# A change to a kernel

A Trainium2 kernel in raw Bass. Each change is traced through the code before it is run; then its result is given, and at the end why.

## The inputs

From the reference program:

~~~python
D_MODEL = 1024
BATCH = 1
SEQ = 1024
DEPTH = 2
DEC_BATCH = 8
DEC_SEQ = 8
PAST_LEN = 256
PAGE_SIZE = 128
MI_HEADS = 4
MI_DQK = 64
MI_DV = 128
MI_CHUNK = 64
GD_HEADS = 4
GD_DK = 128
GD_DV = 128
GD_CONV = 4
GD_CHUNK = 64
NSA_HEADS = 8
NSA_KV_HEADS = 2
HEAD_DIM = 64
CMP_BLOCK = 32
CMP_STRIDE = CMP_BLOCK // 2
CMP_HIDDEN = 256
SEL_BLOCK = 64
SEL_TOPN = 16
WINDOW = 512
FORCE_SCORE = 1e4
FOX_HEADS = 8
Q_BLOCK = 128
N_BUCKETS = 32
MAX_DISTANCE = 128
D_FF = 4 * D_MODEL
EPS = 1e-6
NEG_BIG = -1e30
N_EVEN = (DEPTH + 1) // 2
N_ODD = DEPTH // 2
MI_QKW = MI_HEADS * MI_DQK
MI_VW = MI_HEADS * MI_DV
GD_KW = GD_HEADS * GD_DK
GD_VW = GD_HEADS * GD_DV
GD_CONV_CH = 2 * GD_KW + GD_VW
EVEN_SPLITS = (MI_QKW, MI_QKW, MI_VW, MI_VW, MI_HEADS, MI_HEADS,
               GD_KW, GD_KW, GD_VW, GD_VW, GD_HEADS, GD_HEADS)
EVEN_MIX = MI_VW + GD_VW
NSA_KVW = NSA_KV_HEADS * HEAD_DIM
ODD_MIX = (NSA_HEADS + FOX_HEADS) * HEAD_DIM
kernel_name = 'hybrid_mlstm_gdn_nsa_fox_step'
~~~

The reference program's inputs, by name, type and shape:

~~~text
x_prompt: float32 [1, 1024, 1024]
x_sample: float32 [8, 8, 1024]
state_mlstm_c: float32 [1, 8, 4, 64, 128]
state_mlstm_n: float32 [1, 8, 4, 64]
state_mlstm_m: float32 [1, 8, 4]
state_gdn_s: float32 [1, 8, 4, 128, 128]
state_gdn_conv: float32 [1, 8, 3, 1536]
cache_nsa_kv: float32 [1, 20, 128, 4, 2, 64]
state_nsa_win: float32 [1, 8, 256, 2, 2, 64]
cache_fox_kv: float32 [1, 20, 128, 2, 8, 64]
cache_fox_logf: float32 [1, 20, 128, 8]
page_table: int32 [8, 2]
norm_mix: float32 [2, 1024]
norm_mlp: float32 [2, 1024]
norm_final: float32 [1024]
w_up: float32 [2, 1024, 4096]
w_down: float32 [2, 4096, 1024]
w_in_even: float32 [1, 1024, 3600]
w_out_even: float32 [1, 1024, 1024]
mi_b_i: float32 [1, 4]
mi_b_f: float32 [1, 4]
mi_norm: float32 [1, 512]
gd_conv_w: float32 [1, 4, 1536]
gd_a_log: float32 [1, 4]
gd_dt_bias: float32 [1, 4]
gd_norm: float32 [1, 128]
w_in_odd: float32 [1, 1024, 2848]
w_out_odd: float32 [1, 1024, 1024]
nsa_cmp_pos: float32 [1, 2, 32, 64]
nsa_cmp_w1: float32 [1, 2, 2048, 256]
nsa_cmp_w2: float32 [1, 2, 256, 64]
fox_b_f: float32 [1, 8]
rel_bias: float32 [32, 8]
~~~

## The kernel

This version passes the check below. Parts that the changes do not touch are left out, as marked.

~~~python
from contextlib import ExitStack, contextmanager
import numpy as np
import concourse.bass as bass
from concourse import mybir
F32 = mybir.dt.float32
F32R = mybir.dt.float32r
I32 = mybir.dt.int32
ALU = mybir.AluOpType
ACT = mybir.ActivationFunctionType
AX = mybir.AxisListType.X
P = 128
DM = 1024
# ... lines 13 to 19 left out
NC = NPROMPT // P
# ... lines 21 to 42 left out
        self.nc, self.values, self.found = nc, values, {}
# ... lines 44 to 96 left out
    total = len(tiles)
# ... lines 98 to 100 left out
        pe_, act_, dve_ = s["pe"], s["act"], s["dve"]
# ... lines 102 to 105 left out
        def need(e, who, name):
            e.wait_ge(on[who].sem, on[who].at(name))
# ... lines 108 to 262 left out
                    V.reciprocal(r, r).then_inc(dve_.sem, dve_.mark("rstd"))
                    need(dve, "dve", "rstd")
                    lows = lows[4:]
                V.tensor_tensor(norm["diag"], norm["ident"][:].unsqueeze(1).to_broadcast([P, NC + 1, P]),
                                r.unsqueeze(2).to_broadcast([P, NC + 1, P]), ALU.mult).then_inc(dve_.sem, dve_.mark("diag"))
# ... lines 268 to 299 left out
    gcol, ident, gains = gcols[:, 0], C["ident"], state[0:40, 3072:3072 + P]
# ... lines 301 to 361 left out
                        .then_inc(pool_.sem, pool_.mark(("low", i)))
                    pool.wait_ge(pool_.sem, pool_.at(("low", i)))
# ... lines 364 to 368 left out
                def step(name, ins):
                    ins.then_inc(act_.sem, act_.mark(name))
# ... lines 371 to 389 left out
                def step(name, ins):
                    ins.then_inc(dve_.sem, dve_.mark(name))
# ... lines 392 to 399 left out
                def lower(i):
                    dve.wait_ge(act_.sem, act_.at(("high", i, 1)))
                    step(("low", i), V.tensor_tensor(r32(xT[:, 4:8, wide(i)]), xT[:, 4:8, wide(i)], r32(hn[:, 4:8, wide(i)]), ALU.subtract))
# ... lines 403 to 421 left out
def mlstm(pr, I, O, C, Z, GC, RT, G, gam, blocks, bufs, ps):
    nc = pr.nc
    room = Arena(*bufs)
    order = [NC] + list(range(NC))
# ... lines 426 to 458 left out
    with pr.stage("mlstm", steps=["pe", "act", "dve", "pool"], sems=["sel", "sel0", "masks", "later", "state", "blocks", "gam", "gate", "st"]) as (block, s):
        pe_, act_, dve_, pool_ = s["pe"], s["act"], s["dve"], s["pool"]
# ... lines 461 to 500 left out
            def need(st, name):
                pe.wait_ge(st.sem, st.at(name))
# ... lines 503 to 607 left out
        def _(act):
            A = nc.scalar
            def need(st, name):
                act.wait_ge(st.sem, st.at(name))
            def step(name, ins):
                ins.then_inc(act_.sem, act_.mark(name))
# ... lines 614 to 628 left out
            def squares(i):
                k, r = order.index(i), token_rows(i)
                need(dve_, ("num", i))
                need(dve_, "clear")
                for h in hs4:
                    if h or k:
                        need(act_, ("junk", k, h - 1) if h else ("ssq", order[k - 1]))
                    ins = A.activation(junk[0:r], num[0:r, k, h, :], ACT.Square, accum_out=ssq[0:r, k, h:h + 1])
                    step(("junk", k, h) if h < 3 else ("ssq", i), ins)
# ... lines 638 to 663 left out
            def need(st, name):
                pool.wait_ge(st.sem, st.at(name))
            def step(name, ins):
                ins.then_inc(pool_.sem, pool_.mark(name))
                pool.wait_ge(pool_.sem, pool_.at(name))
# ... lines 669 to 687 left out
                step(("low", k), E.tensor_tensor(r32(Z[:, 4:8, w]), Z[:, 4:8, w], r32(Z[:, 0:4, w]), ALU.subtract))
# ... lines 689 to 691 left out
            def step(name, ins):
                ins.then_inc(dve_.sem, dve_.mark(name))
            def need(st, name):
                dve.wait_ge(st.sem, st.at(name))
# ... lines 696 to 824 left out
def deltanet(pr, I, O, C, Z, GC, RT, beta_rows, G, gam, W, following, bufs, ps):
# ... lines 826 to 837 left out
    S, kd = (t[:, 0:1024].rearrange("p (a h t) -> p a h t", a=2, h=4) for t in sample2)
# ... lines 839 to 849 left out
    V = [half_columns(blocks[:, 1024:1536]), half_columns(inv[0][:, 4:8].rearrange("p i h t -> p (i h t)"))]
# ... lines 851 to 858 left out
    late = Arena(rings)
    x, xt = late([P, 2, 4, P]), late([P, 2, 4, P])
    late = Arena(blocks)
    mm = late([P, 2, 2, 4, P])
    kb = late([P, 2, 4, P])
    late = Arena(sample)
    t1, nwt, vn, junk = late([P, 4, P]), late([P, 4, P]), late([P, 4, P]), late([P, P])
# ... lines 866 to 874 left out
    order = [NC] + list(range(NC))
# ... lines 876 to 901 left out
    with pr.stage("delta", steps=["pe", "act", "dve", "pool"], sems=["state", "beta", "low", "lower", "inverse"] + [f"x{i}" for i in range(NC)] + ["out", "last", "gate0", "gate1"] + FIRST) as (block, s):
        pe_, act_, dve_, pool_ = s["pe"], s["act"], s["dve"], s["pool"]
        @block.sync
        def _(sp):
# ... lines 906 to 909 left out
            def blocks_out(i):
                sp.wait_ge(dve_.sem, dve_.at(("mt", i)))
                for b in range(4):
                    w = slice(32 * b, 32 * b + 32)
                    sp.dma_start(LOW[i // 4][:, i % 4, w, :].rearrange("h p t -> p h t"), mt[w, i, :, w]).then_inc(s["low"], 16)
            def blocks_in(g):
                sp.wait_ge(s["low"], 16 * 16 * (g + 1))
                for u in (0, 1):
                    sp.dma_start(U[g][64 * u:64 * u + 64], LOW[g].rearrange("h c (b s) t -> (h c b) s t", s=32)).then_inc(s["lower"], 16)
# ... lines 919 to 943 left out
            for k in range(NC + 1):
# ... lines 945 to 951 left out
                    sp.wait_ge(dve_.sem, dve_.at(("S", NC - 1)))
                    sp.dma_start(O["p_gdn_s"][0, 0].rearrange("h k v -> k h v"), S[:, NC % 2]).then_inc(s["last"], 16)
                i = order[k]
                sp.dma_start(gate[:, k % 2, :, 0:token_rows(i)], G[4:8, :, cols(i)].rearrange("h p t -> p h t")).then_inc(s[f"gate{k % 2}"], 16)
            sp.wait_ge(s["last"], 16)
        @block.tensor
        def _(pe):
            def need(st, name):
                pe.wait_ge(st.sem, st.at(name))
# ... lines 961 to 1095 left out
            for i in range(NC):
                more = i + 1 < NC
# ... lines 1098 to 1128 left out
            def need(st, name):
                act.wait_ge(st.sem, st.at(name))
            def step(name, ins):
                ins.then_inc(act_.sem, act_.mark(name))
# ... lines 1133 to 1227 left out
        def _(pool):
            G_ = nc.gpsimd
            def need(st, name):
                pool.wait_ge(st.sem, st.at(name))
            def step(name, ins):
                ins.then_inc(pool_.sem, pool_.mark(name))
                pool.wait_ge(pool_.sem, pool_.at(name))
# ... lines 1235 to 1264 left out
            def low(k):
                w = wide(order[k])
                need(act_, ("high", k))
                step(("low", k), G_.tensor_tensor(r32(Z[:, 16:20, w]), Z[:, 16:20, w], r32(Z[:, 8:12, w]), ALU.subtract))
# ... lines 1269 to 1290 left out
        def _(dve):
            V_ = nc.vector
            def step(name, ins):
                ins.then_inc(dve_.sem, dve_.mark(name))
            def need(st, name):
                dve.wait_ge(st.sem, st.at(name))
# ... lines 1297 to 1306 left out
            def prepare(i):
# ... lines 1308 to 1317 left out
                M, A = (mts[0:r], ats[0:r]) if i == NC else (mt[:, i], at[:, i])
# ... lines 1319 to 1324 left out
            def strengths(g):
                dve.wait_ge(s["lower"], 32 * (g + 1))
# ... lines 1327 to 1374 left out
                step(("t1", i, l), V_.tensor_tensor(t1, T1, spread(GC[:, i, 64:68], P), ALU.mult))
# ... lines 1376 to 1409 left out
            for i in range(NC):
                more = i + 1 < NC
# ... lines 1412 to 1415 left out
                    step(("S", i), V_.tensor_copy(S[:, 1], SU))
# ... lines 1417 to 1441 left out
def layer0_products(pr, I, O, C, hn, low, Z, zg, GC, RT, row, rstd, W, conv_state, gate_tile, G, beta_rows, saved, room, ps):
# ... lines 1443 to 1450 left out
    Q = quarter
# ... lines 1452 to 1463 left out
    total = 29
# ... lines 1465 to 1470 left out
    order = []
# ... lines 1472 to 1476 left out
    with pr.stage("products", steps=["pe", "act", "dve", "pool"],
                  sems=["w0", "w1", "high", "split", "small", "keep", "saved", "beta", "st", "G0", "G1"]) as (block, s):
        pe_, act_, dve_, pool_ = s["pe"], s["act"], s["dve"], s["pool"]
# ... lines 1480 to 1483 left out
        diag = GC
        @block.sync
        def _(sp):
# ... lines 1487 to 1496 left out
            for q, n in ((0, "mi_b_i"), (1, "mi_b_f"), (3, "gd_dt_bias")):
                sp.dma_start(bias[Q[q], :], I[n].rearrange("a h -> h a")).then_inc(s["small"], 16)
# ... lines 1499 to 1504 left out
            for g in range(3, total):
# ... lines 1506 to 1518 left out
                if g >= 25:
                    n = g - 25
                    sp.wait_ge(act_.sem, act_.at(("gate", n)))
                    sp.dma_start(G[n], gt[n % 2]).then_inc(s[f"G{n % 2}"], 16)
            for n in range(4, 8):
                sp.wait_ge(act_.sem, act_.at(("gate", n)))
                sp.dma_start(G[n], gt[n % 2]).then_inc(s[f"G{n % 2}"], 16)
            sp.wait_ge(s["st"], 16 * 8)
            for n in (0, 1):
                sp.wait_ge(s[f"G{n}"], 16 * 4)
# ... lines 1529 to 1531 left out
            def step(name, ins):
                ins.then_inc(pool_.sem, pool_.mark(name))
                pool.wait_ge(pool_.sem, pool_.at(name))
# ... lines 1535 to 1546 left out
        def _(pe):
            claimed = []
            def need(st, name):
                pe.wait_ge(st.sem, st.at(name))
# ... lines 1551 to 1557 left out
            def product(g):
                acc = claim(("product", g))
# ... lines 1560 to 1584 left out
            def spread(j):
                acc = claim(("spread", j))
# ... lines 1587 to 1621 left out
            def step(name, ins):
                ins.then_inc(act_.sem, act_.mark(name))
            def need(st, name):
                act.wait_ge(st.sem, st.at(name))
# ... lines 1626 to 1675 left out
        def _(dve):
            V = nc.vector
            def step(name, ins):
                ins.then_inc(dve_.sem, dve_.mark(name))
            def need(st, name):
                dve.wait_ge(st.sem, st.at(name))
# ... lines 1682 to 1684 left out
            step("diag", V.tensor_tensor(diag[:], C["ident"][:].unsqueeze(1).to_broadcast([P, NC + 1, P]), rstd.unsqueeze(2).to_broadcast([P, NC + 1, P]), ALU.mult))
# ... lines 1686 to 1739 left out
                step("t3", V.tensor_tensor(R["t3"], R["t3"], R["mp"], ALU.add))
# ... lines 1741 to 1749 left out
            def scale_rows(g):
                what = ("product", g)
                acc, dst = view[what], Z[:, 8 + conv_of[g] if g in conv_of else mlstm_of[g], :]
# ... lines 1753 to 1758 left out
            for g in range(total):
                what = ("product", g)
                need(pe_, what)
                acc = view[what]
# ... lines 1763 to 1771 left out
                elif g in gate_of:
                    n = gate_of[g]
                    if n >= 2:
                        dve.wait_ge(s[f"G{n % 2}"], 16 * (n // 2))
# ... lines 1776 to 1826 left out
def residual_tiles(ws, x, xT, first, total=None, squares=None, high=None, low=None, gcols=None, rounded=True, need={}):
    tiles = []
    for n in range(8):
        def steps_for(t, n=n):
# ... lines 1831 to 1839 left out
            def sum_up(e, acc):
                return e.tensor_tensor(total[:, cut], total[:, cut], squares(n)[:, cut], ALU.add)
            def lower(e, acc):
                return e.scalar_tensor_tensor(out=r32(low[:, n, cut]), in0=xT[:, n, cut], scalar=gcols[:, n:n + 1], in1=r32(high[:, n, cut]),
                                              op0=ALU.mult, op1=ALU.subtract)
# ... lines 1845 to 1858 left out
        tiles.append(dict(w=ws(n), x=x, steps=steps, release=0, need=need if n == 0 else {}, size=len(steps) // 3 if parts else 0))
    return tiles
def mlp_fourteen(pr, I, layer, ps, W, wslots, rawn, hid, xT, x, u, row, gx, norm, ending, saved=None):
# ... lines 1862 to 1867 left out
    hw, qw, hid0 = TOK // 2, TOK // 4, 12 * (TOK // 2)
    G = DFF // (2 * P)
    Q = G // 2
    total, squares, high, low, gcols, rounded = (ending.get(n) for n in ("total", "squares", "high", "low", "gcols", "rounded"))
# ... lines 1872 to 1885 stand in the diff
            r, c = quads[m]
            k0 = TP * (k + 4 * r) + hw * c
            return flats[:, k0:k0 + hw]
        k0 = hw * (4 * extras[m] + k)
        return extra_flats[:, k0:k0 + hw]
# ... lines 1891 to 1916 left out
    def acc(i):
        return ps[:, 1024 * i:1024 * (i + 1)].rearrange("p (c n) -> p c n", n=512)[:, :, 0:qw]
# ... lines 1919 to 1937 stand in the diff
    with pr.stage(f"mlp{layer}", steps=["pe", "act", "dve", "pool"],
                  sems=["second", "w0", "w1"] + stores + [f"op{m}{b}" for m in order for b in (0, 1)] + [f"stored{y}" for y in range(8)]) as (block_, s_):
        pe_, act_, dve_, pool_ = s_["pe"], s_["act"], s_["dve"], s_["pool"]
        @block_.sync
        def _(sp):
            def need(st, name):
                sp.wait_ge(st.sem, st.at(name))
            def load_weights(s):
                q, p = (s - G) // 2, (s - G) % 2
                for x in (0, 1):
                    for y in (0, 1):
                        to = block(s, 10 * x + y + 11)
                        if s < G:
                            to = to.rearrange("p (k m) -> p k m", k=4)
                            src = weight_rows(dict(w=wu[512 * y:512 * (y + 1), 256 * s + P * x:256 * s + P * (x + 1)]))
                        else:
                            to = to.rearrange("p (k m) -> p k m", k=2)
                            src = wd[512 * q:512 * (q + 1), 512 * x + 256 * p:512 * x + 256 * (p + 1)].rearrange("(k j p) m -> j p k m", k=2, j=2)[y]
                        sp.dma_start(to, src).then_inc(s_[f"w{s % 2}"], 16)
            def store(g, m):
                name = parked[m]
                need(*{"1": (act_, ("square", g, "h11")), "2": (act_, ("square", g, "h21")), "3": (act_, ("square", g, "h22")),
                       "5": (dve_, ("t1", g)), "6": (dve_, ("t2", g)), "7": (dve_, ("t3", g)), "4": (dve_, ("t4", g))}[m])
                sp.dma_start(hid[g, stored_as[m]], park(name, g)).then_inc(s_[parked_sem(name, g)[0]], 16)
            def load_operand(q, m):
                if q < 2:
                    need(pe_, ("M", top, m))
                else:
                    need(pe_, ("N", 2 * (q - 2) + 1, m, 1))
                for g in (2 * q, 2 * q + 1):
                    sem, value = parked_sem(parked[m], g)
                    sp.wait_ge(s_[sem], value)
                sp.dma_start(pair(m, q % 2)[1], hid[2 * q:2 * q + 2, stored_as[m]].rearrange("g p n -> p g n")).then_inc(s_[f"op{m}{q % 2}"], 16)
            sp.dma_start(second, weight_rows(dict(w=wu[:, P:2 * P]))).then_inc(s_["second"], 16)
# ... lines 1972 to 1996 stand in the diff
                q, p = d // 2, d % 2
                again = p == 1 and q + 2 < Q
                for m in "1563" if again else "":
                    load_operand(q + 2, m)
                if d + 2 < 2 * Q:
# ... lines 2002 to 2013 left out
        def _(pe):
            def need(st, name):
                pe.wait_ge(st.sem, st.at(name))
# ... lines 2017 to 2033 left out
            for k in range(KT):
                if lows:
                    need(dve_, ("norm_low", k))
# ... lines 2037 to 2043 stand in the diff
            done(m, "spread")
            need(pool_, "second_low")
# ... lines 2046 to 2053 left out
            def up(s, m):
# ... lines 2055 to 2066 left out
                for k in range(4):
                    if s == 1 and m in "5674":
                        need(pool_ if m == "5" else dve_, ("x_low", m, k))
                    for a, b in HALVES:
                        mm = product(up_acc(s, m), w[a][:, k], operand(m, k)[b], start=(m in "152" and k == 0 and (a, b) == HALVES[0]),
                                     stop=(k == 3 and (a, b) == HALVES[-1]))
# ... lines 2073 to 2082 stand in the diff
                if p == 0:
                    need(dve_, ("operand_low", q, m))
                w = [slot((G + d, m), half).rearrange("p (k n) -> p k n", k=2) for half in (0, 1)]
# ... lines 2086 to 2097 left out
        def freed(st_wait, job):
# ... lines 2099 to 2103 left out
            st_wait(pe_, ("M", s, m) if s < G else ("N", s - G, m, 1))
# ... lines 2105 to 2108 left out
        def _(act):
            A = nc.scalar
            def need(st, name):
                act.wait_ge(st.sem, st.at(name))
            def step(name, ins):
                ins.then_inc(act_.sem, act_.mark(name))
            def high_of(job):
                s, m = job
                if m in "567" or m == "3":
                    need(pool_, ({"5": "s1", "6": "s2", "7": "s3", "3": "s4"}[m], s))
                else:
                    weights_here(act, s)
                if m not in "53":
                    freed(need, job)
                step(("high", job), A.activation(r32(slot(job, 0)), source(job), ACT.Copy))
            def x_high(m, k):
                hi, lo = operand(m, k)
                need(dve_, ("x", m, k))
                step(("x_high", m, k), A.activation(r32(hi), lo, ACT.Copy))
# ... lines 2128 to 2130 left out
                step(("square", g, name), A.activation(t, t, ACT.Square))
            def first(s, m):
                name = {"1": "h11", "5": "h22", "6": "h12"}[m]
# ... lines 2134 to 2140 stand in the diff
                act.wait_ge(s_[f"op{m}{q % 2}"], 16 * (q // 2 + 1))
                step(("operand_high", q, m), A.activation(r32(hi), lo, ACT.Copy))
            for k in range(4):
                step(("plain", k), A.activation(operand("5", k)[1], xT[:, k, 0:hw], ACT.Copy, scale=gx[:, k:k + 1]))
            need(dve_, "mean")
# ... lines 2146 to 2151 stand in the diff
            step("row8", A.activation(norm["row"][:, 0:NPROMPT], row8, ACT.Copy))
            step("row", A.activation(norm["row"][:, NPROMPT:TP], row_end, ACT.Copy))
            high_of(jobs[0])
            for k in range(4):
                x_high("6", k)
# ... lines 2157 to 2167 stand in the diff
                if s < G and m in "156":
                    first(s, m)
                if j + 4 < len(jobs):
                    high_of(jobs[j + 4])
# ... lines 2172 to 2183 left out
        def _(pool):
            V = nc.gpsimd
            def need(st, name):
                pool.wait_ge(st.sem, st.at(name))
            def step(name, ins):
                ins.then_inc(pool_.sem, pool_.mark(name))
            def s1(s):
                weights_here(pool, s)
                freed(need, (s, "5"))
# ... lines 2193 to 2202 stand in the diff
                need(pool_, ("s2", s))
                step(("s4", s), V.tensor_tensor(slot((s, "3"), 1), block(s, 12), block(s, 11), ALU.subtract))
            def low_of(job):
                need(act_, ("high", job))
                step(("low", job), V.tensor_tensor(r32(slot(job, 1)), source(job), r32(slot(job, 0)), ALU.subtract))
            def x_low(m, k):
                hi, lo = operand(m, k)
                need(act_, ("x_high", m, k))
                need(dve_, ("x", "6", k))
                step(("x_low", m, k), V.tensor_tensor(r32(lo), lo, r32(hi), ALU.subtract))
# ... lines 2213 to 2230 stand in the diff
                y = [z for z in down if z[1] == t].index((n, t))
                before = [z for z in down if z[1] == t][y - 1]
                if before[0]:
                    need(pool_, ("sum_up",) + before)
                else:
                    need(act_, ("squared", 0, t))
                step(("sum_up", n, t), V.tensor_tensor(total[:, c], total[:, c], squares(n)[:, c], ALU.add))
        @block_.vector
        def _(dve):
            V = nc.vector
            def need(st, name):
                dve.wait_ge(st.sem, st.at(name))
            def step(name, ins):
                ins.then_inc(dve_.sem, dve_.mark(name))
# ... lines 2245 to 2248 left out
            def x_sum(m, k):
                kk, t, other = {"5": (k, 1, "5"), "6": (k + 4, 1, "5"), "4": (k + 4, 0, "6"), "7": (k, 0, "6")}[m]
                if m == "5":
                    need(act_, ("plain", k))
                else:
                    need(dve_, ("x", other, k))
                step(("x", m, k), V.scalar_tensor_tensor(out=operand(m, k)[1], in0=xT[:, kk, hw * t:hw * t + hw], scalar=gx[:, kk:kk + 1],
                                                         in1=operand(other, k)[1], op0=ALU.mult, op1=ALU.subtract))
            def x_low(m, k):
                hi, lo = operand(m, k)
                need(act_, ("x_high", m, k))
                if m == "6":
                    need(dve_, ("x", "7", k))
                    need(dve_, ("x", "4", k))
                step(("x_low", m, k), V.tensor_tensor(r32(lo), lo, r32(hi), ALU.subtract))
            def hidden(g, name, src):
                t = 1 if name in ("h12", "h22") else 0
                step(("hidden", g, name), V.scalar_tensor_tensor(out=two(park(name, g)), in0=src, scalar=0.0, in1=two(norm["row"][:, hw * t:hw * t + hw]),
                                                                 op0=ALU.max, op1=ALU.mult))
            def more(s, m):
# ... lines 2269 to 2272 left out
                step(("more", s, name), V.tensor_tensor(t, t, acc(up_acc(s, m)), ALU.add))
                need(dve_, ("more", s, name))
                hidden(s, name, t)
            def parked_free(name, g):
# ... lines 2277 to 2287 stand in the diff
                step(("t2", g), V.tensor_tensor(park("t2", g), park("h22", g), park("t1", g), ALU.subtract))
                step(("t3", g), V.tensor_tensor(park("h12", g), park("h12", g), park("h22", g), ALU.subtract))
            def last_difference(g):
                need(act_, ("square", g, "h21"))
                need(dve_, ("t2", g))
                parked_free("t4", g)
                step(("t4", g), V.tensor_tensor(park("t4", g), park("h21", g), park("t2", g), ALU.subtract))
            def added(d, m, i):
# ... lines 2296 to 2313 left out
            def lower(n, t):
                c = slice(hw * t, hw * t + hw)
                need(act_, ("scaled", n, t))
                y = down.index((n, t))
                dve.wait_ge(s_[f"stored{y % 8}"], 16 * (y // 8 + 1))
                step(("lower", n, t), V.scalar_tensor_tensor(out=r32(low[:, n, c]), in0=xT[:, n, c], scalar=gcols[:, n:n + 1], in1=r32(high[:, n, c]),
                                                             op0=ALU.mult, op1=ALU.subtract))
# ... lines 2321 to 2325 left out
            token_means(V, dve_, r, sums)
            for k in range(len(lows))[2:4]:
# ... lines 2328 to 2339 stand in the diff
            need(pe_, ("plain", 0))
# ... lines 2341 to 2384 stand in the diff
    def __getitem__(self, key):
        p, k, t = key
        return self.z[p, self.which[k], t]
def layer0(pr, I, O, Cc, xT, hn, wslots, row, rstd, gcols, ps):
# ... lines 2389 to 2393 left out
    G = nc.dram_tensor("gate_tiles", [8, P, TP], F32).ap()
    beta_rows = nc.dram_tensor("beta_rows", [4, TP], F32).ap()
    with ExitStack() as c:
        Z = two_ways(nc, c, "Z", [P, 20, TP])
        zflat = Z[:].rearrange("p k t -> p (k t)")
        zg = c.enter_context(nc.sbuf_tensor("zg", [P, TP], F32))
        GC = c.enter_context(nc.sbuf_tensor("GC", [P, NC + 1, P], F32))
# ... lines 2401 to 2412 left out
        last = residual_tiles(lambda n: I["w_out_even"][0][:, P * n:P * (n + 1)],
                              (Tiles(Z, [0, 1, 2, 3, 8, 9, 10, 11]), Tiles(Z, [4, 5, 6, 7, 16, 17, 18, 19])), xT, 0,
                              total=row[:], squares=lambda n: zg[:], high=hn, gcols=gcols[:, 1])
        with ExitStack() as c2:
# ... lines 2417 to 2420 left out
            gam, more = c2.enter_context(nc.sbuf_tensor("gam", [P, 5], F32)), c2.enter_context(nc.sbuf_tensor("more0", [P, 1820], F32))
# ... lines 2422 to 2449 left out
def token_major(pr, I, O, W, xs, panel, total, rstd, stage_buf, gates, ones, ahead, stored, ps):
# ... lines 2451 to 2453 left out
    with pr.stage("tokmajor", steps=["pe", "act", "dve"],
                  sems=["w0", "w1", "first0", "first1", "first2", "first3", "halves", "hist", "rowvalid", "pages", "ahead_raw", "ahead_high", "ahead_low"]) as (block, s):
        pe_, act_, dve_ = s["pe"], s["act"], s["dve"]
# ... lines 2457 to 2546 left out
        def half(e, st, par, gates_step):
            for u, (n, i) in enumerate(units):
# ... lines 2549 to 2558 left out
                scale = rstd[0:r, i:i + 1]
# ... lines 2560 to 2570 left out
        def _(act):
# ... lines 2572 to 2576 left out
            nc.scalar.activation(rstd, rstd, ACT.Sqrt).then_inc(act_.sem, act_.mark("root"))
            act.wait_ge(dve_.sem, dve_.at("rstd"))
# ... lines 2579 to 2584 left out
        def _(dve):
            nc.vector.memset(gates[:, NC, :], 0.0).then_inc(dve_.sem, dve_.mark("gate_zero"))
            dve.wait_ge(dve_.sem, dve_.at("gate_zero"))
            nc.vector.memset(rstd, 1.0).then_inc(dve_.sem, dve_.mark("r"))
# ... lines 2589 to 2596 left out
            nc.vector.reciprocal(rstd, rstd).then_inc(dve_.sem, dve_.mark("rstd"))
            dve.wait_ge(dve_.sem, dve_.at("rstd"))
# ... lines 2599 to 2627 left out
        pe_, act_, dve_ = s["pe"], s["act"], s["dve"]
        @block.sync
        def _(sp):
            def need(st, name):
                sp.wait_ge(st.sem, st.at(name))
# ... lines 2633 to 2685 left out
            def need(st, name):
                pe.wait_ge(st.sem, st.at(name))
# ... lines 2688 to 2777 left out
            def need(st, name):
                act.wait_ge(st.sem, st.at(name))
            def step(name, ins):
                ins.then_inc(act_.sem, act_.mark(name))
# ... lines 2782 to 2813 left out
            def step(name, ins):
                ins.then_inc(dve_.sem, dve_.mark(name))
            def need(st, name):
                dve.wait_ge(st.sem, st.at(name))
# ... lines 2818 to 2887 left out
def nsa_ahead(e, I, O, W, Q, mix, sem):
# ... lines 2889 to 2893 left out
    e.dma_start(swapped, Q[64:128, 0:2, 0:2 * P]).then_inc(sem, 16)
# ... lines 2895 to 2897 left out
def fox_attention(pr, I, O, C, W, T, mix, two, rest, ps):
    nc = pr.nc
    Q, F = T["Q"], T["F"]
# ... lines 2901 to 2903 left out
    V, prob, mixq = rest([P, NC, 4, 3 * HD]), rest([P, 3, 512]), rest([P, NC, 2, HD])
# ... lines 2905 to 2943 left out
    with pr.stage("fox", steps=["pe", "act", "dve", "pool"], sems=["v0", "v1", "ahead", "copy0", "copy1", "row0", "row1"]) as (block, s):
        pe_, act_, dve_, pool_ = s["pe"], s["act"], s["dve"], s["pool"]
# ... lines 2946 to 2948 left out
        def top(m):
# ... lines 2950 to 2952 left out
        def high_of(h):
            return act_ if h < 2 else pool_
# ... lines 2955 to 2964 left out
        def copy_keys(e, h):
            x = h % 2
            e.wait_ge(high_of(h).sem, high_of(h).at(("k_high", h)))
# ... lines 2968 to 3003 left out
        def _(pe):
            def need(st, name):
                pe.wait_ge(st.sem, st.at(name))
# ... lines 3007 to 3024 left out
            def maxima(m):
# ... lines 3026 to 3036 left out
                mm.then_inc(pe_.sem, pe_.mark(("top", m)))
# ... lines 3038 to 3043 left out
                pe.transpose(MISC[0:4, 0:P], nm[:, h % 2, 4 * q:4 * q + 4], C["ident"][:]).then_inc(pe_.sem, pe_.mark(("nr", h, q)))
# ... lines 3045 to 3103 left out
        def _(act):
            def need(st, name):
                act.wait_ge(st.sem, st.at(name))
# ... lines 3107 to 3112 left out
            nc.scalar.activation(r32(nF[:, 0, :]), F[0:8, :], ACT.Copy, scale=-1.0).then_inc(act_.sem, act_.mark("nFhigh"))
# ... lines 3114 to 3176 left out
            def step(name, ins):
                ins.then_inc(dve_.sem, dve_.mark(name))
            def need(st, name):
                dve.wait_ge(st.sem, st.at(name))
# ... lines 3181 to 3189 left out
                step(("top", m), V_.tensor_reduce(part[:, h % 2, i, (1 if i >= 4 and a else 0):(1 if i >= 4 and a else 0) + 1],
                                                  top(m)[:, 0:b - a], AX, ALU.max))
# ... lines 3192 to 3246 left out
def nsa_attention(pr, I, O, C, W, T, mix, wflat, two, rest, ps):
    nc = pr.nc
    Q, gates = T["Q"], T["gates"]
# ... lines 3250 to 3254 left out
    V = {"sel": rest([P, NC, 3 * HD]), "win": rest([P, NC, 3 * HD]), "cmp": rest([64, 3 * HD])}
# ... lines 3256 to 3305 left out
    with pr.stage("nsa", steps=["pe", "act", "dve", "pool"],
                  sems=["v", "far", "qs1", "qs2", "vc", "sample", "copy_k0", "copy_k1", "copy0", "copy1", "copy2", "row0", "row1", "row2"]) as (block, s):
        pe_, act_, dve_, pool_ = s["pe"], s["act"], s["dve"], s["pool"]
# ... lines 3309 to 3311 left out
        def top(m):
# ... lines 3313 to 3323 left out
        def _(sp):
# ... lines 3325 to 3351 left out
            sp.dma_start(QS[0:64, :, 2 * P:NPROMPT], Q[64:128, 0:2, 2 * P:NPROMPT]).then_inc(s["qs1"], 16)
            sp.dma_start(QS[64:128], Q[0:64, 2:4, 0:NPROMPT]).then_inc(s["qs2"], 16)
# ... lines 3354 to 3360 left out
        def _(pe):
            def need(st, name):
                pe.wait_ge(st.sem, st.at(name))
# ... lines 3364 to 3379 left out
            def maxima(m):
# ... lines 3381 to 3404 left out
                mm.then_inc(pe_.sem, pe_.mark(("top", m)))
# ... lines 3406 to 3411 left out
                pe.transpose(MISC[0:16, 0:P], nm[:, u % 2, :], C["ident"][:]).then_inc(pe_.sem, pe_.mark(("nr", u)))
# ... lines 3413 to 3468 left out
            def need(st, name):
                act.wait_ge(st.sem, st.at(name))
# ... lines 3471 to 3528 left out
        def _(pool):
            def q_low(u):
                pool.wait_ge(act_.sem, act_.at(("q_high", u)))
                for other in (0, 1):
                    src, to = query(u, other)
                    pool.wait_ge(pool_.sem, pool_.count)
                    nc.gpsimd.tensor_tensor(to(r32(QB[:])), src, to(r32(QA[:])), ALU.subtract) \
                        .then_inc(pool_.sem, pool_.mark(("q_low", u) if other else ("q_low_own", u)))
            def add(u):
                pool.wait_ge(dve_.sem, dve_.at(("out", u, "win")))
                pool.wait_ge(pool_.sem, pool_.count)
                nc.gpsimd.tensor_tensor(mixq[:, u % 2], mixq[:, u % 2], part_out[:, 0], ALU.add).then_inc(pool_.sem, pool_.mark(("added", u)))
                pool.wait_ge(dve_.sem, dve_.at(("out", u, "cmp")))
                pool.wait_ge(pool_.sem, pool_.at(("added", u)))
# ... lines 3543 to 3561 left out
            def step(name, ins):
                ins.then_inc(dve_.sem, dve_.mark(name))
            def need(st, name):
                dve.wait_ge(st.sem, st.at(name))
# ... lines 3566 to 3687 left out
def sample_attention(pr, I, O, C, W, T, mix, wflat, following, arena, ps):
    nc = pr.nc
    Q, gS, FS, Bs, Bcs, kcS, vcS = T["Q"], T["gS"], T["FS"], T["Bs"], T["Bcs"], T["kcS"], T["vcS"]
# ... lines 3691 to 3700 left out
    with pr.stage("sample", steps=["pe", "act", "dve", "pool"], sems=["in0", "in1", "in2", "in3", "new", "same", "mask"] + FIRST) as (block, s):
        pe_, act_, dve_, pool_ = s["pe"], s["act"], s["dve"], s["pool"]
        KT = [bank(ps, n % 2).rearrange("p (x k) -> p x k", x=2) for n in range(3)]
        S = ps[0:NS, 1024:2560].rearrange("p (k n) -> p k n", k=3)
# ... lines 3705 to 3737 left out
            def need(st, name):
                pe.wait_ge(st.sem, st.at(name))
# ... lines 3740 to 3829 left out
            def need(st, name):
                act.wait_ge(st.sem, st.at(name))
            def step(name, ins):
                ins.then_inc(act_.sem, act_.mark(name))
# ... lines 3834 to 3871 left out
            def need(st, name):
                pool.wait_ge(st.sem, st.at(name))
            def step(name, ins):
                ins.then_inc(pool_.sem, pool_.mark(name))
                pool.wait_ge(pool_.sem, pool_.at(name))
# ... lines 3877 to 3894 left out
            def step(name, ins):
                ins.then_inc(dve_.sem, dve_.mark(name))
            def need(st, name):
                dve.wait_ge(st.sem, st.at(name))
# ... lines 3899 to 3962 left out
def layer1(pr, I, O, C, xT, hn, wslots, row, rstd, ps):
# ... lines 3964 to 3966 left out
    with ExitStack() as c:
        def sb(n, shape, dt=F32):
            return c.enter_context(nc.sbuf_tensor(n, shape, dt))
        T = {"Q": two_ways(nc, c, "Q", [P, 8, TP]), "gates": sb("gates", [P, NC + 1, 32]), "F": sb("F", [P, NPROMPT]), "FS": sb("FS", [NS, TK]),
# ... lines 3971 to 3978 left out
        with ExitStack() as c2:
# ... lines 3980 to 3982 left out
            rows = c2.enter_context(nc.sbuf_tensor("rows", [P, 4, 512], F32))
# ... lines 3984 to 3992 left out
                return e.scalar_tensor_tensor(out=v3(T["Q"][:, n, :]), in0=acc, scalar=HD ** -0.5, in1=v3(row[:]), op0=ALU.mult, op1=ALU.mult)
            c0 = P * n if n < 4 else FQ0 + P * (n - 4)
            tiles.append(dict(w=w[:, c0:c0 + P], x=(hn, xT), steps=[("dve", scaled)]))
        with ExitStack() as c2:
            w1 = c2.enter_context(nc.sbuf_tensor("cmp_w1", [P, 2, 16, 256], F32))
            with nc.sbuf_tensor("raw2", [P, 2, KT, P], F32) as raw:
# ... lines 3999 to 4002 left out
            more = c2.enter_context(nc.sbuf_tensor("more", [P, 4600], F32))
# ... lines 4004 to 4015 left out
        pe_, act_, dve_ = s["pe"], s["act"], s["dve"]
# ... lines 4017 to 4044 left out
            act.wait_ge(dve_.sem, dve_.at("rstd"))
# ... lines 4046 to 4053 left out
            nc.vector.reciprocal(rstd, rstd).then_inc(dve_.sem, dve_.mark("rstd"))
            dve.wait_ge(dve_.sem, dve_.at("rstd"))
# ... lines 4056 to 4101 left out
    scale = np.array([[P] * 4 + [1] * 4, [1 / P] * 8])
# ... lines 4103 to 4133 left out
def program(nc, I, O, values):
    pr = Program(nc, values)
    with ExitStack() as c:
# ... lines 4137 to 4142 left out
        rstd = c.enter_context(nc.sbuf_tensor("rstd", [P, NC + 1], F32))[:]
        gcols = c.enter_context(nc.sbuf_tensor("gcols", [P, 5, KT], F32))
# ... lines 4145 to 4200 left out
        ins = {k[3:]: nc.dram_tensor(k, v.shape, mybir.dt.from_np(v.dtype), kind="ExternalInput").ap() for k, v in arrays.items()}
# ... lines 4202 to 4207 left out
~~~

## The check

Each version is built for the chip and then run in the instruction-level simulator with its race detector on. The run must end, and the outputs must be finite and agree with the reference within bounds. A version can fail by a data race, a semaphore race, a deadlock, NaN or inf, wrong values, a read of memory that it has not written, or a refusal by the build. The simulator fills memory that was never written with NaN and refuses most reads of bytes that still belong to an earlier tile.

## Change 1, to the kernel above

~~~diff
--- before.py
+++ after.py
@@ -1872,14 +1872,18 @@
     lows = norm["lows"]
     order, slot_of = "1563724", (0, 2, 1, 3)
     top = G - 1
-    jobs = [(s, m) for s in range(1, 2 * G) for m in order]
+    jobs = []
+    for s in range(1, 2 * G):
+        sequence = "125637" if s < G else "1256374" if s == 2 * G - 1 else order
+        late = [(s - 1, "4")] if 1 < s <= G else []
+        jobs += [(s, "1")] + late + [(s, m) for m in sequence[1:]]
     at_job = {job: j for j, job in enumerate(jobs)}
     quads, extras = {"1": (0, 0), "2": (1, 0), "3": (1, 1), "7": (0, 1)}, {"5": 0, "6": 1, "4": 2}
     stored_as = {"1": 0, "2": 1, "3": 2, "5": 3, "6": 4, "7": 5, "4": 6}
     parked = {"1": "h11", "2": "h21", "3": "h22", "5": "t1", "6": "t2", "7": "h12", "4": "t4"}
-    down = [(0, 1), (1, 1), (4, 1), (5, 1), (0, 0), (1, 0), (4, 0), (5, 0), (2, 1), (3, 1), (6, 1), (7, 1), (2, 0), (3, 0), (6, 0), (7, 0)]
+    down = [(0, 1), (1, 1), (4, 1), (5, 1), (0, 0), (1, 0), (4, 0), (5, 0), (2, 0), (3, 0), (2, 1), (3, 1), (6, 1), (7, 1), (6, 0), (7, 0)]
     closes = {(14, "3"): down[0:2], (14, "7"): down[2:4], (14, "2"): down[4:6], (14, "4"): down[6:8],
-              (15, "7"): down[8:12], (15, "2"): down[12:14], (15, "4"): down[14:16]}
+              (15, "2"): down[8:10], (15, "7"): down[10:14], (15, "4"): down[14:16]}
     adds_to = {"1": (0, 0), "5": (4, 1), "6": (0, 1), "3": (0, 1), "7": (4, 1), "2": (0, 0), "4": (4, 0)}
     def half_of(m, k, flats, extra_flats):
         if m in quads:
@@ -1919,19 +1923,16 @@
     def up_acc(s, m):
         return 1 if m in "53" else 2 if m == "2" else 0 if s % 2 else 3
     def down_acc(d, m, i):
-        chain, other = ((3, 1), (2, 0)) if d % 2 == 0 else ((2, 0), (3, 1))
+        chain, other = ((2, 3), (1, 0)) if d % 2 == 0 else ((1, 0), (2, 3))
         return (other if m in "532" else chain)[i]
     def weights_there(s):
         return f"w{s % 2}", 64 * ((s + 1) // 2)
+    turn_at = {}
+    for q in range(Q):
+        for y, m in enumerate(order):
+            turn_at.setdefault(at_job[(top, m)] + 3 if q == 0 else at_job[(G + 2 * q - 2, "1")] + 6 + y, []).append((q, m))
     def turns(j):
-        s, x = 1 + j // 7, j % 7
-        y = j - 7 * (G - 2) - 3
-        found = [(0, order[y])] if 0 <= y < 7 else []
-        for q in range(1, Q):
-            y = j - 7 * (G - 1 + 2 * (q - 1)) - 6
-            if 0 <= y < 7:
-                found.append((q, order[y]))
-        return found
+        return turn_at.get(j, [])
     sums, row8, row_end = bank(ps, 7)[:, 0:NC + 1], ps[:, 3072:4096], bank(ps, 2)[:, CH:CH + TP - NPROMPT]
     width = [token_rows(i) for i in range(NC + 1)]
     stores = [f"st_{n}" for n in ("h11", "h12", "h22", "h21", "t1", "t2", "t4")]
@@ -1972,25 +1973,26 @@
             load_weights(1)
             need(pool_, "second_low")
             load_weights(2)
-            for m in "3156724":
+            for m in "1536724":
                 store(0, m)
-            for s in range(1, top):
+            for s in range(1, top + 1):
+                if s == top:
+                    load_operand(0, "2")
+                store(s, "1")
+                if s == top:
+                    load_operand(0, "5")
                 need(pool_, ("low", (s, "4")))
                 load_weights(s + 2)
-                for m in "3156724":
+                for m in "637" if s == top else "":
+                    load_operand(0, m)
+                for m in "5367":
                     store(s, m)
-            for m in "1563":
-                load_operand(0, m)
-            need(pool_, ("low", (top, "4")))
-            load_weights(top + 2)
-            load_operand(0, "7")
-            store(top, "3")
-            load_operand(0, "2")
-            for m in "1567":
-                store(top, m)
-            load_operand(0, "4")
-            for m in "24":
-                store(top, m)
+                if s == top - 1:
+                    load_operand(0, "1")
+                store(s, "2")
+                if s == top:
+                    load_operand(0, "4")
+                store(s, "4")
             for m in order:
                 load_operand(1, m)
             for d in range(2 * Q):
@@ -2037,7 +2039,7 @@
                 for t in (1, 0):
                     m = product(t, wa[0][:, k], XL[:, plain(k, t)], start=False, stop=(k == KT - 1))
             done(m, ("plain", 0))
-            need(dve_, "diag")
+            need(act_, "diag")
             for i in range(NC + 1):
                 dst = row8[:, P * i:P * i + P] if i < NC else row_end[:, 0:NS]
                 m = pe.matmul(dst, W["ones"][0:width[i]], norm["diag"][0:width[i], i, 0:width[i]], start=True, stop=True)
@@ -2073,10 +2075,10 @@
                 done(mm, ("M", s, m))
             def room(d, m, i):
                 if m == "1":
-                    return ("added", d - 1, "2", i) if d else (("hidden", top - 1, "h21"), ("more", top, "h12"))[i]
-                if m == "5":
-                    return ("added", d - 1, "4", i) if d else (("more", top, "h11"), ("hidden", top, "h21"))[i]
-                return ("added", d, {"6": "1", "3": "5", "7": "6", "2": "3", "4": "7"}[m], i)
+                    return ("added", d - 1, "2", i) if d else (("more", top, "h11"), ("hidden", top - 1, "h21"))[i]
+                if m == ("2" if d == 2 * Q - 1 else "5"):
+                    return ("added", d - 1, "4", i) if d else (("more", top, "h12"), ("hidden", top, "h21"))[i]
+                return ("added", d, {"6": "1", "3": "5", "7": "6", "2": "3", "4": "7", "5": "2"}[m], i)
             def downward(d, m):
                 q, p = d // 2, d % 2
                 need(pool_, ("low", (G + d, m)))
@@ -2134,7 +2136,7 @@
                 need(pe_, ("M", s, m))
                 sem, value = parked_sem(name, s - 1)
                 act.wait_ge(s_[sem], value)
-                need(dve_, ("t3", s - 1))
+                need(dve_, ("t1" if m == "1" else "t3", s - 1))
                 step(("first", s, name), A.activation(two(park(name, s)), acc(up_acc(s, m)), ACT.Copy))
             def operand_high(q, m):
                 hi, lo = pair(m, q % 2)
@@ -2146,6 +2148,10 @@
             step("root", A.activation(norm["r"], norm["r"], ACT.Sqrt))
             act.wait_ge(s_["second"], 16)
             step("second_high", A.activation(r32(wslots[:, 1]), second, ACT.Copy))
+            need(dve_, "rstd")
+            for i in range(NC + 1):
+                ins = A.activation(norm["diag"][:, i, :], norm["ident"][:], ACT.Copy, scale=norm["r"][:, i:i + 1])
+            step("diag", ins)
             for k in range(4):
                 x_high("5", k)
             need(pe_, "spread")
@@ -2157,11 +2163,12 @@
             high_of(jobs[1])
             square(0, "h12")
             square(0, "h11")
-            for m in "47":
-                for k in range(4):
-                    x_high(m, k)
+            for k in range(4):
+                x_high("7", k)
             square(0, "h22")
             high_of(jobs[2])
+            for k in range(4):
+                x_high("4", k)
             high_of(jobs[3])
             square(0, "h21")
             for j, (s, m) in enumerate(jobs):
@@ -2193,10 +2200,10 @@
                 step(("s1", s), V.tensor_tensor(slot((s, "5"), 1), block(s, 21), block(s, 22), ALU.add))
             def s3(s):
                 need(pool_, ("s1", s))
+                need(pool_, ("low", (s, "1")))
                 step(("s3", s), V.tensor_tensor(block(s, 21), block(s, 21), block(s, 11), ALU.subtract))
             def s2(s):
                 need(pool_, ("s3", s))
-                need(pool_, ("low", (s, "1")))
                 step(("s2", s), V.tensor_tensor(block(s, 11), block(s, 21), block(s, 22), ALU.add))
             def s4(s):
                 freed(need, (s, "3"))
@@ -2213,18 +2220,18 @@
             need(act_, "second_high")
             step("second_low", V.tensor_tensor(r32(wslots[:, 3]), second, r32(wslots[:, 1]), ALU.subtract))
             for s, m in jobs:
-                if m == "1":
+                if m == "5":
                     s1(s)
-                if m == "5":
+                if m == "6":
                     s3(s)
                     s2(s)
-                if m == "6":
+                if m == "3":
                     s4(s)
                 low_of((s, m))
                 if (s, m) == jobs[0]:
                     for k in range(4):
                         x_low("5", k)
-            ups = [(n, t) for n, t in down if n]
+            ups = [(n, t) for n, t in down[:14] if n]
             for n, t in ups:
                 c = slice(hw * t, hw * t + hw)
                 need(act_, ("squared", n, t))
@@ -2277,11 +2284,12 @@
                 if g:
                     sem, value = parked_sem(name, g - 1)
                     dve.wait_ge(s_[sem], value)
-            def differences(g):
+            def first_difference(g):
                 need(act_, ("square", g, "h12"))
                 need(act_, ("square", g, "h11"))
                 parked_free("t1", g)
                 step(("t1", g), V.tensor_tensor(park("t1", g), park("h12", g), park("h11", g), ALU.subtract))
+            def next_differences(g):
                 need(act_, ("square", g, "h22"))
                 need(dve_, ("t1", g))
                 parked_free("t2", g)
@@ -2328,12 +2336,9 @@
                 low_tile(k)
             need(act_, "root")
             step("rstd", V.reciprocal(r, r))
-            need(dve_, "rstd")
-            step("diag", V.tensor_tensor(norm["diag"], norm["ident"][:].unsqueeze(1).to_broadcast([P, NC + 1, P]),
-                                         r.unsqueeze(2).to_broadcast([P, NC + 1, P]), ALU.mult))
             for k in range(len(lows))[4:8]:
                 low_tile(k)
-            for m in "56":
+            for m in "5674":
                 for k in range(4):
                     x_sum(m, k)
             need(act_, "row")
@@ -2341,44 +2346,53 @@
             hidden(0, "h12", acc(1))
             hidden(0, "h11", acc(0))
             for k in range(4):
-                x_sum("4", k)
+                x_low("6", k)
             need(pe_, ("plain", 1, 1))
+            hidden(0, "h22", acc(2))
+            first_difference(0)
             for k in range(4):
-                x_sum("7", k)
-            hidden(0, "h22", acc(2))
-            for k in range(4):
-                x_low("6", k)
+                x_low("7", k)
+            next_differences(0)
             need(pe_, ("plain", 1, 0))
             hidden(0, "h21", acc(3))
-            for m in "74":
-                for k in range(4):
-                    x_low(m, k)
-            differences(0)
+            for k in range(4):
+                x_low("4", k)
             last_difference(0)
             waiting = []
             for j, (s, m) in enumerate(jobs):
                 d = s - G
-                if s < G:
+                if m == "4" and s < G:
+                    need(pe_, ("M", s, "4"))
+                    parked_free("h21", s)
+                    need(dve_, ("t4", s - 1))
+                    hidden(s, "h21", acc(up_acc(s, "4")))
+                elif s < G:
                     if m in "372":
                         more(s, m)
-                    if m == "2":
-                        differences(s)
-                    if m == "4":
-                        need(pe_, ("M", s, "4"))
-                        parked_free("h21", s)
-                        need(dve_, ("t4", s - 1))
-                        hidden(s, "h21", acc(up_acc(s, "4")))
-                        last_difference(s)
                 else:
                     added(d, m, 0)
                     added(d, m, 1)
-                for q, mm in turns(j):
+                if m == "7" and s < G:
+                    first_difference(s)
+                if m == "1" and 1 < s <= G:
+                    next_differences(s - 1)
+                if (m == "2" and 1 < s < G) or (s, m) == (G, "5"):
+                    last_difference(s - 1)
+                for q, mm in turns(j - 1):
                     operand_low(q, mm)
                 for n, t in waiting:
                     lower(n, t)
                 waiting = closes.get((d, m), []) if low is not None else []
-            for n, t in waiting:
-                lower(n, t)
+            for n, t in down[14:]:
+                c = slice(hw * t, hw * t + hw)
+                need(act_, ("squared", n, t))
+                if n == 6:
+                    need(pool_, ("sum_up",) + down[9])
+                else:
+                    need(dve_, ("sum_up", 6, t))
+                step(("sum_up", n, t), V.tensor_tensor(total[:, c], total[:, c], squares(n)[:, c], ALU.add))
+                if waiting:
+                    lower(n, t)
 class Tiles:
     def __init__(self, z, which):
         self.z, self.which = z, which
~~~

### Trace

1. The hunks, in diff order.
- `jobs` is rebuilt: for s < 16 "2" moves to second place, up to s=16 `(s-1,"4")` follows `(s,"1")`, and the last s runs "1256374". `down` and `closes` are reordered.
- `down_acc` gets new PSUM pairs, and `turns` becomes a table.
- SP: the order of stores and operand loads changes.
- PE: it waits for `diag` from ACT, and `room` changes.
- ACT: `first` for h11 waits t1, nine `diag` activations are added, and `x_high("7")` and `x_high("4")` are split.
- Pool: s1, s3/s2 and s4 each move later, to before "5", "6" and "3", and `ups` loses two entries.
- DVE: `differences` is split, `diag` is removed, `x_sum` of "7" and "4" moves up, `operand_low` uses `turns(j - 1)`, and it takes the last two `sum_up`.

2. Jobs. DFF = 4096, so G = 16, top = 15, Q = 8. s=1 gives 1,2,5,6,3,7. s=2 gives 1,(1,4),2,5,6,3,7. s=16 gives (16,1),(15,4),5,6,3,7,2,4. s=31 gives 1,2,5,6,3,7,4. Each (s,"4") with s<16 appears exactly once. `(s,"4")` is still the last job reading weights s, so `need(pool_, ("low", (s, "4")))` before `load_weights(s + 2)` still covers the whole buffer.

3. Turns. Let b be the index of (15,1). Then (0,"1") turns at b+3, "2" at b+5, "5" at b+6, "6" at b+7, "3" at b+8, "7" at b+9, "4" at b+11. DVE runs each lower part one job later: b+4, b+6, b+7, b+8, b+9, b+10, b+12. PE uses them at b+7 ("1"), b+9, b+10, b+11, b+12, b+13 ("2") and b+14 ("4"). Every one precedes its consumer in DVE order. No cycle here.

4. PSUM in the down phase. At d=0 the chain is (2,3) and the other pair is (1,0). Job "1" waits `("more", top, "h11")` for acc 2 and `("hidden", top - 1, "h21")` for acc 3, which is `up_acc(14,"4")`. Job "5" waits `("more", top, "h12")` for acc 1 and `("hidden", top, "h21")` for acc 0, the accumulator of (15,"4"). At d=1 chain (1,0) waits added "2" of d=0, and pair (2,3) waits added "4". At d=15 "2" comes first and waits added(14,"4"), then "5" waits added(15,"2"). The Trainium skill wants PSUM guarded by bank, and these waits do it.

5. Weight sums on Pool. s1 reads blocks 21 and 22, s3 overwrites 21 after `("s1", s)`, and s2 overwrites 11 after `("s3", s)`. Could s2 overwrite block 11 before product 1's low part has read it? s3 now waits `("low", (s, "1"))`, and s2 waits s3, so no.

6. Parked tiles, s in the middle. `first` h11 at (s,1) needs t1(s-1), made at DVE job (s-1,7), and the h11 store. h22 at (s,5) needs t3(s-1), made at DVE job (s,1). `hidden(s-1,"h21")` needs t4(s-2), made at (s-1,2). SP's order h11, t1, h22, t2, t3, h21, t4 matches the production order. The ACT squares sit in left-out lines; nothing printed makes a cycle.

7. Ending. At d=15, "2" completes n=2,3 t=0 (`down[8:10]`), "3" and "7" complete `down[10:14]`, "4" completes `down[14:16]`. `down[9]` is (3,0), so DVE's `("sum_up", 6, 0)` waits Pool's last write to the t=0 half, and (7,0) waits DVE's own tick. Pool's remaining work touches the t=1 half. Closed.

8. `diag` on ACT. `need(dve_, "rstd")` orders the reciprocal before the scale reads. Scale as a [P,1] operand is legal. Only the ninth activation increments; the Trainium skill states ScalarE's queue as strict FIFO. PE's wait now names the ACT mark. The DVE self-wait on rstd went with the block that needed it.

9. The moved `x_sum`. Before, DVE ran "56", waited `row` and `("plain", 0)`, ran "4", then `need(pe_, ("plain", 1, 1))`, and only then "7". Now `for m in "5674"` runs all four before any of those waits. Where does "7" write? `out=operand(m, k)[1]`, the low half. `half_of` gives quads for "1","2","3","7": "7" is (0,1), so `k0 = TP * k + hw`, the second token half of k tiles 0..3 inside `flats`. "5", "6" and "4" lie in `extra_flats`.

10. Is that memory in use? No `x_sum` makes operands "1", "2" and "3"; `x_sum` and `x_high` build only "5","6","7","4". The products on "1","2","3" therefore read the input itself, so the quads of `flats` are the input's high and low tiles, and quad "7" is its fourth quarter (k 0..3, t=1). PE reads this input in the plain products: `product(t, wa[0][:, k], XL[:, plain(k, t)], ...)` for t in (1,0), ending in `("plain", 0)`, and again for the second column tile, ending in `("plain", 1, 1)`. The definitions of `operand` and `plain` are left out, but the old place of "7", right behind `("plain", 1, 1)`, fits this reading, while "4" in the extras did not need it.

11. Does another wait order it? In the new code `x_sum("7", k)` waits only `need(dve_, ("x", "6", k))`, and that goes back to "5", which waits ACT `("plain", k)`, an ACT copy of xT and not a PE mark. Earlier DVE waits are `root` and the token means, which precede the plain products' end. PE's second plain tile starts after `diag`, `spread` and Pool's `second_low`, none of which DVE has waited on. So DVE overwrites XL at k 0..3, t=1 with nothing ordering it after PE's reads.

12. The high half follows. ACT's `x_high("7", k)` waits only `("x", "7", k)` and its own order after `square(0, "h11")`, which implies `("plain", 0)` but not `("plain", 1, 1)`. It can overwrite XH quad (0,1) while the second plain product reads it. The `x_high` wait formerly carried the PE wait through `x_sum("7")`.

13. Weighing. Jobs, PSUM rooms, sums and parked tiles close on the printed lines. The lost ordering of `x_sum("7")` behind the plain products is met at the start of the stage on every schedule as a missing edge; wrong hidden values could follow, but the race detector should report the unordered accesses first. The doubt left is the unprinted `operand` and `plain`. The forecast is a data race on the low input tiles.

Verdict before the run: it fails with a data race (chance of passing: 13 in 100).

### Result

The version failed with a data race.

~~~text
RaceCondition: Single-core race (core 0)
WRITE(low0) without proper synchronization with prior op READ(low0_r32) which is PE instruction #3980, but this WRITE is only synchronized with PE instructions through #3915.
Prior Instruction I-8399 :  PE Matmult wait:S[mlp0_dve]>=2 out=[dt.float32@ps_set+1024:[[4096, 128], [1, 272]]] in=[dt.float32r@low0_r32_set+544:[[8736, 128], [1, 272]], dt.float32r@wslots_r32_set:[[4096, 128], [1, 128]]] start_tensor_calc=False stop_tensor_calc=False tile_size=(128, 128) tile_position=(0, 0) 
Current Instruction I-16347 : DVE TensorScalarPtr wait:S[mlp0_dve]>=17 out=[dt.float32@low0_set+544:[[8736, 128], [1, 544]]] in=[dt.float32@xT_set:[[8736, 128], [1, 544]], dt.float32@gcols_set+8:[[40, 128], [1, 1]], dt.float32@u01_set+2176:[[8736, 128], [1, 544]]] op0=AluOpType.mult reverse0=False op1=AluOpType.subtract reverse1=False apply_transpose=False is_tensor_scalar_addr=False is_scalar_tensor_tensor=True is_tensor_tensor_scan=False negate_second_output=False  update:S[mlp0_dve]++1
~~~

## Trying a fix

Steps 9 to 12 found it: DVE I-16347, waiting only `mlp0_dve` 17, is `x_sum("7", 0)` writing 544 columns at `low0_set+544`, while PE I-8399, #3980, reads them; DVE is ordered only through PE #3915. Restoring the `("plain", 1, 1)` wait also covers `x_high("7")`. "4" returns behind `row` and `("plain", 0)`, its checked place.

~~~diff
--- before.py
+++ after.py
@@ -2339,5 +2339,5 @@
             for k in range(len(lows))[4:8]:
                 low_tile(k)
-            for m in "5674":
+            for m in "56":
                 for k in range(4):
                     x_sum(m, k)
@@ -2347,6 +2347,10 @@
             hidden(0, "h11", acc(0))
             for k in range(4):
+                x_sum("4", k)
+            need(pe_, ("plain", 1, 1))
+            for k in range(4):
+                x_sum("7", k)
+            for k in range(4):
                 x_low("6", k)
-            need(pe_, ("plain", 1, 1))
             hidden(0, "h22", acc(2))
             first_difference(0)
~~~

The overwrite of the low input quarter now follows both plain products that read it, and `x_high("7")` inherits that order. `x_low("6")` still follows both sums that read its tile. The PE wait needs `diag`, `spread` and `second_low`, none of which needs a later DVE step, so no cycle appears. The main risk is a second fault in the rebuilt jobs, the operand turns or the ending, which the early race could have hidden. Chance of passing: 77 in 100.

The patched version passed the check.

The run confirms that putting `x_sum("7", k)` behind `need(pe_, ("plain", 1, 1))` removes the race; the patched version was not run on a chip. The patch cures the fault but likely adds more order than needed. The message does not name "4", whose early place from the change is given up as well. "reads them" is too wide: the matmul reads 272 of the 544 columns.

## Why change 1 failed

The rule is from the Trainium skill: engines run independently, and unsynchronised access to the same memory is a real hazard. Before the change, `need(pe_, ("plain", 1, 1))` stood directly before the loop of `x_sum("7", k)` and covered both column tiles' reads of that t=1 half.

A chip could feed overwritten low parts to the matmuls; this was not run.

The trace in hindsight. The forecast was right, and steps 9, 10 and 11 decide it. In step 10, `("plain", 1, 1)` closes only the t=1 half of the second column tile, as the separate wait on `("plain", 1, 0)` before `hidden(0, "h21", acc(3))` shows.

Step 10 inferred the input tiles from partly left-out definitions; the message settles that doubt for the low tile. Step 11 covers both plain tiles; the reported read is most likely in the first.

Step 12's second fault, `x_high("7", k)` overwriting the high tiles, was not reported, and no run tested it alone. The patched version does not have it, since `("x", "7", k)` there follows `("plain", 1, 1)`. Step 4's match of the "more" names to accumulators and step 6's squares rest on left-out lines.

To carry over. When a step that writes over an input tile moves earlier on its engine, list the waits it jumps over and check whether one of them was the only order behind another engine's last reads of that tile.
